# A change to a kernel

A Trainium2 kernel in Tile. Each change is traced through the code before it is run; then its result is given, and at the end why.

## The inputs

From the reference program:

~~~python
D_MODEL = 1024
BATCH = 1
SEQ = 512
DEPTH = 1
CHUNK = 128
SGU_WIDTH = D_MODEL
SGU_GROUPS = 4
SGU_GROUP_DIM = SGU_WIDTH // SGU_GROUPS
RET_HEADS = 4
RET_QK_DIM = 256
RET_V_DIM = 256
RET_WIDTH = RET_HEADS * RET_V_DIM
D_FF = 2816
ROPE_BASE = 10000.0
NORM_EPS = 1e-6
IN_WIDTHS = (SGU_WIDTH, SGU_WIDTH, RET_HEADS * RET_QK_DIM, RET_HEADS * RET_QK_DIM,
             RET_WIDTH, RET_WIDTH, D_MODEL, D_MODEL)
IN_WIDTH = sum(IN_WIDTHS)
kernel_name = "hybrid_sgu_retention_macaron_block"
_drawn_inputs = setup_inputs
def setup_inputs(seed: int = 0) -> dict:
    key = jax.random.key(seed)
    ks = jax.random.split(key, 24)
    L, D = DEPTH, D_MODEL
    def nrm(k, shape, scale):
        return jax.random.normal(k, shape, jnp.float32) * scale
    base_logit = jnp.log(2.0 ** (5.0 + jnp.arange(RET_HEADS, dtype=jnp.float32)) - 1.0)
    return {
        "x": nrm(ks[0], (BATCH, SEQ, D), 1.0),
        "ffn1_norm": 1.0 + nrm(ks[1], (L, D), 0.02),
        "ffn1_w_gate": nrm(ks[2], (L, D, D_FF), D ** -0.5),
        "ffn1_w_up": nrm(ks[3], (L, D, D_FF), D ** -0.5),
        "ffn1_w_down": nrm(ks[4], (L, D_FF, D), D_FF ** -0.5),
        "mix_norm": 1.0 + nrm(ks[5], (L, D), 0.02),
        "w_in": nrm(ks[6], (L, D, IN_WIDTH), D ** -0.5),
        "b_in": nrm(ks[7], (L, IN_WIDTH), 0.02),
        "sgu_norm_g": 1.0 + nrm(ks[8], (L, SGU_WIDTH), 0.02),
        "sgu_norm_b": nrm(ks[9], (L, SGU_WIDTH), 0.02),
        "sgu_w_s": nrm(ks[10], (L, SGU_GROUPS, CHUNK, CHUNK), CHUNK ** -0.5),
        "sgu_b_s": 1.0 + nrm(ks[11], (L, SGU_GROUPS, CHUNK), 0.1),
        "ret_decay_logit": jnp.broadcast_to(base_logit, (L, 2, RET_HEADS)) + nrm(ks[12], (L, 2, RET_HEADS), 0.05),
        "w_branch_a": nrm(ks[13], (L, SGU_WIDTH, D), SGU_WIDTH ** -0.5),
        "w_branch_b": nrm(ks[14], (L, RET_WIDTH, D), RET_WIDTH ** -0.5),
        "w_out": nrm(ks[15], (L, D, D), D ** -0.5),
        "ffn2_norm": 1.0 + nrm(ks[16], (L, D), 0.02),
        "ffn2_w_gate": nrm(ks[17], (L, D, D_FF), D ** -0.5),
        "ffn2_w_up": nrm(ks[18], (L, D, D_FF), D ** -0.5),
        "ffn2_w_down": nrm(ks[19], (L, D_FF, D), D_FF ** -0.5),
        "final_norm": 1.0 + nrm(ks[20], (D,), 0.02),
    }
def setup_inputs(seed=0):
    import zlib
    import numpy as np
    out = dict(_drawn_inputs(seed))
    spreads = {}
    factors = {'ffn1_norm': 5.317,
     'mix_norm': 3.243,
     'b_in': 3.532,
     'sgu_norm_g': 71.14,
     'sgu_norm_b': 65.517,
     'ffn2_norm': 31.209,
     'final_norm': 25.865,
     'sgu_b_s': 12.9,
     'ret_decay_logit': 4.048}
    for name, (base, spread) in spreads.items():
        noise = np.random.default_rng([zlib.crc32(name.encode()), seed]).standard_normal(out[name].shape)
        drawn = base * np.exp(spread * noise) if base else spread * noise
        out[name] = __import__('jax').numpy.asarray(drawn.astype(out[name].dtype))
    for name, factor in factors.items():
        out[name] = (out[name] * factor).astype(out[name].dtype)
    return out
~~~

## The kernel

This version passes the check below.

~~~python
from contextlib import ExitStack
import numpy as np
import concourse.bass as bass
import concourse.tile as tile
from concourse import mybir
from concourse._compat import with_exitstack
F32 = mybir.dt.float32
F32R = mybir.dt.float32r
BF16 = mybir.dt.bfloat16
AF = mybir.ActivationFunctionType
ALU = mybir.AluOpType
P = 128
WARM = 9
S = 512
D = 1024
KT = D // P
DFF = 2816
NF = DFF // P
HEADS = 4
NT = S // P
CHUNK = 128
GROUPS = 4
EPS = 1e-6
ENGINES = {mybir.EngineType.PE, mybir.EngineType.SP, mybir.EngineType.Activation, mybir.EngineType.DVE, mybir.EngineType.Pool}
EW = S + 3 * P
OFF_U, OFF_V, OFF_Q, OFF_K, OFF_VR, OFF_G, OFF_GA, OFF_GB = (i * 1024 for i in range(8))
C_G1, C_GM, C_G2, C_GF, C_B = 0, 8, 16, 24, 32
C_N = 96
R_BV, R_BVR, R_SG, R_SB, R_BS, R_DEC = 0, 1024, 2048, 3072, 4096, 4608
R_N = 4616
@with_exitstack
def block_kernel(ctx, tc, xT, wg1, wu1, wd1, w_in, wa, wb, wo, wg2, wu2, wd2, cols_d, rows_d, ws_d, cos_d, sin_d, out):
    nc = tc.nc
    act = ctx.enter_context(tc.tile_pool(name="act", bufs=60))
    wp = ctx.enter_context(tc.tile_pool(name="wp", bufs=2))
    sc = ctx.enter_context(tc.tile_pool(name="sc", bufs=6))
    sm = ctx.enter_context(tc.tile_pool(name="sm", bufs=2))
    const = ctx.enter_context(tc.tile_pool(name="const", bufs=1))
    ps = ctx.enter_context(tc.tile_pool(name="ps", bufs=8, space=bass.MemoryType.PSUM))
    dram = ctx.enter_context(tc.tile_pool(name="dram", bufs=1, space=bass.MemoryType.DRAM))
    def A(name, dt=F32R):
        return act.tile([P, S], dt, tag="act", name=name)
    def T(name):
        return sc.tile([P, S], F32, tag="t", name=name)
    def PS(name):
        return ps.tile([P, S], F32, tag="ps", name=name)
    cols = const.tile([P, C_N], F32, name="cols")
    ones = const.tile([P, P], F32, name="ones")
    nc.vector.memset(ones, 1.0)
    ones_r = const.tile([P, P], F32R, name="ones_r")
    nc.vector.tensor_copy(ones_r, ones)
    ident = const.tile([P, P], F32, name="ident")
    nc.gpsimd.memset(ident, 0.0)
    nc.gpsimd.affine_select(out=ident, in_=ident, compare_op=ALU.not_equal, fill=1.0, base=0,
                            pattern=[[-1, P]], channel_multiplier=1)
    neghalf = const.tile([P, NT], F32, name="neghalf")
    nc.vector.memset(neghalf, -0.5)
    def split(src, name, lo_pool=None):
        hi = A(name + "_hi")
        nc.scalar.copy(hi, src)
        lo = A(name + "_lo") if lo_pool is None else lo_pool.tile([P, S], F32R, tag="lo", name=name + "_lo")
        nc.vector.tensor_tensor(out=lo, in0=src, in1=hi.bitcast(F32), op=ALU.subtract)
        return hi, lo
    def load_w(w, k0, nk, c0, nc_, name):
        raw = wp.tile([P, nk, nc_], F32, tag="raw", name=name + "_raw")
        nc.sync.dma_start(
            out=raw, in_=w[k0 * P:(k0 + nk) * P, c0:c0 + nc_].rearrange("(k p) c -> p k c", p=P))
        hi = wp.tile([P, nk, nc_], F32R, tag="whi", name=name + "_whi")
        nc.scalar.copy(hi, raw)
        lo = wp.tile([P, nk, nc_], F32R, tag="wlo", name=name + "_wlo")
        nc.vector.tensor_tensor(out=lo, in0=raw, in1=hi.bitcast(F32), op=ALU.subtract)
        return hi, lo
    def mm3(o, lhi, llo, rhi, rlo, first, last):
        nc.tensor.matmul(o, lhi, rhi, start=first, stop=False)
        nc.tensor.matmul(o, lhi, rlo, start=False, stop=False)
        nc.tensor.matmul(o, llo, rhi, start=False, stop=last)
    def proj(o, wt, j, acts, first=True, last=True):
        whi, wlo = wt
        n = len(acts)
        for k, (hi, lo) in enumerate(acts):
            mm3(o, whi[:, k, j * P:(j + 1) * P], wlo[:, k, j * P:(j + 1) * P], hi, lo,
                first and k == 0, last and k == n - 1)
    class Norm:
        def __init__(self, name):
            self.name, self.acc = name, None
        def add(self, src):
            sq = T(self.name + "_sq")
            self.ins = [nc.scalar.activation(sq, src, AF.Square).ins]
            if self.acc is not None:
                self.ins.append(nc.vector.tensor_tensor(out=sq, in0=sq, in1=self.acc, op=ALU.add).ins)
            self.acc = sq
        def behind(self):
            stack = ExitStack()
            for ins in self.ins:
                stack.enter_context(tc.issue_after(ins))
            return stack
        def stats(self, n):
            pt = PS(self.name + "_pss")
            pv = pt[:, 0:2 * NT].rearrange("p (j two) -> p j two", two=2)
            for j in range(NT):
                nc.tensor.matmul(pv[:, j, :], self.acc[:, j * P:(j + 1) * P], ones[:, 0:2], start=True, stop=True)
            var = sm.tile([P, NT], F32, tag="var", name=self.name + "_var")
            nc.vector.tensor_scalar(out=var, in0=pv[:, :, 0], scalar1=1.0 / n, scalar2=EPS, op0=ALU.mult, op1=ALU.add)
            tok = sm.tile([P, NT], F32, tag="tok", name=self.name + "_tok")
            nc.gpsimd.tensor_tensor(out=tok, in0=var, in1=neghalf, op=ALU.pow)
            tok_hi = sm.tile([P, NT], F32R, tag="tok_hi", name=self.name + "_tok_hi")
            nc.vector.tensor_copy(tok_hi, tok)
            tok_lo = sm.tile([P, NT], F32, tag="tok_lo", name=self.name + "_tok_lo")
            nc.vector.tensor_tensor(out=tok_lo, in0=tok, in1=tok_hi.bitcast(F32), op=ALU.subtract)
            self.diag = []
            for part, t in (("hi", tok_hi.bitcast(F32)), ("lo", tok_lo)):
                dg = A(self.name + "_diag_" + part)
                nc.vector.tensor_tensor(
                    out=dg.rearrange("p (j i) -> p j i", i=P),
                    in0=ident.unsqueeze(1).broadcast_to([P, NT, P]),
                    in1=t.unsqueeze(2).broadcast_to([P, NT, P]), op=ALU.mult)
                self.diag.append(dg)
            return tok
        def spread(self):
            pb = PS(self.name + "_pbc")
            nc.tensor.matmul(pb, ones_r, self.diag[0], start=True, stop=False)
            nc.tensor.matmul(pb, ones_r, self.diag[1], start=False, stop=True)
            return pb
        def spread_sb(self):
            bc = A(self.name + "_bc", F32)
            nc.scalar.copy(bc, self.spread())
            return bc
    def scaled_split(x, col, name):
        g = cols[:, col:col + 1]
        hi = A(name + "_hi")
        nc.scalar.activation(hi, x, AF.Copy, scale=g)
        lo = A(name + "_lo")
        nc.vector.scalar_tensor_tensor(out=lo, in0=x, scalar=g, in1=hi.bitcast(F32), op0=ALU.mult, op1=ALU.subtract)
        return hi, lo
    started = []
    def ffn(tag, x, h, norm, wg, wu, wd, on_x, first=None, last=None, last_weights=None, aside=None):
        bc = None
        hidden = {}
        chunks = [(0, 8), (8, 8), (16, 6)]
        def weights(p):
            wgt = load_w(wg, 0, KT, p * 256, 256, f"{tag}g{p}")
            with norm.behind() if p == 0 else ExitStack():
                return wgt, load_w(wu, 0, KT, p * 256, 256, f"{tag}u{p}")
        def gate_up(p, wt):
            nonlocal bc
            pss = []
            for j in range(2):
                pg = PS(f"{tag}pg")
                proj(pg, wt[0], j, h)
                if bc is None and j == 0:
                    norm.stats(D)
                pu = PS(f"{tag}pu")
                proj(pu, wt[1], j, h)
                pss.append((pg, pu))
                if bc is None:
                    bc = norm.spread_sb()
            return pss
        def evacuate(p, pss):
            for j, (pg, pu) in enumerate(pss):
                tgt = T(f"{tag}tg")
                nc.vector.tensor_tensor(out=tgt, in0=pg, in1=bc, op=ALU.mult)
                nc.scalar.activation(tgt, tgt, AF.Silu)
                tut = T(f"{tag}tu")
                nc.vector.tensor_tensor(out=tut, in0=pu, in1=bc, op=ALU.mult)
                nc.vector.tensor_tensor(out=tut, in0=tut, in1=tgt, op=ALU.mult)
                hidden[2 * p + j] = split(tut, f"{tag}hid")
        def down(c):
            f0, nf = chunks[c]
            acts = [hidden.pop(f0 + i) for i in range(nf)]
            for mp in range(4):
                wt = load_w(wd, f0, nf, mp * 256, 256, f"{tag}d{c}_{mp}")
                pd = [PS(f"{tag}pd") for _ in range(2)]
                for j in range(2):
                    proj(pd[j], wt, j, acts[:-2], last=False)
                for j in range(2):
                    whi, wlo = wt
                    for i, (hi, lo) in enumerate(acts[-2:]):
                        k = nf - 2 + i
                        mm3(pd[j], whi[:, k, j * P:(j + 1) * P], wlo[:, k, j * P:(j + 1) * P], hi, lo, False, i == 1)
                for j in range(2):
                    m = 2 * mp + j
                    nc.vector.scalar_tensor_tensor(out=x[m], in0=pd[j], scalar=0.5, in1=x[m], op0=ALU.mult, op1=ALU.add)
                    if c == len(chunks) - 1:
                        on_x(m)
        p0 = 0
        if first is not None:
            with tc.manual_schedule(engines=ENGINES):
                pss0 = first([(PS(f"{tag}pg"), PS(f"{tag}pu")) for _ in range(2)])
                wt = weights(1)
                for k in range(KT):
                    norm.add(x[k])
                pss = gate_up(1, wt)
                for eng in (mybir.EngineType.SP, mybir.EngineType.Activation, mybir.EngineType.DVE):
                    started.append([i for i in nc.cur_bb.bb.instructions if i.engine == eng][-1])
            evacuate(0, pss0)
            evacuate(1, pss)
            p0 = 2
        for p in range(p0, NF // 2):
            wt = weights(p)
            if last is not None and p == NF // 2 - 1:
                last_w = last_weights(wd, *chunks[2])
            evacuate(p, gate_up(p, wt))
            if p == 4:
                down(0)
            if p == 6 and aside is not None:
                aside()
            if p == 8:
                down(1)
        if last is None:
            down(2)
        else:
            f0, nf = chunks[2]
            last(last_w, [hidden.pop(f0 + i) for i in range(nf)])
    x = [A(f"x{k}", F32) for k in range(KT)]
    h = []
    norm = Norm("n1")
    def first(pss):
        warm = T("warm")
        nc.vector.memset(warm[:, 0:S // 2], 0.0)
        nc.scalar.activation(neghalf, neghalf, AF.Silu)
        nc.vector.memset(neghalf, -0.5)
        pw = PS("warm")
        for _ in range(WARM):
            nc.tensor.matmul(pw, warm[:, 0:P // 2].bitcast(BF16), warm[:, 0:S // 2].bitcast(BF16), start=True, stop=True)
        for k in range(KT):
            nc.sync.dma_start(out=x[k], in_=xT[k * P:(k + 1) * P, :])
            if k == 0:
                nc.sync.dma_start(out=cols, in_=cols_d)
            raw = A("first_raw", F32)
            for i, w in enumerate((wg1, wu1)):
                nc.sync.dma_start(out=raw[:, 256 * i:256 * (i + 1)], in_=w[k * P:(k + 1) * P, 0:256])
            h.append(scaled_split(x[k], C_G1 + k, "h1"))
            whi, wlo = split(raw, "first")
            for j in range(2):
                for i in range(2):
                    js = slice(256 * i + j * P, 256 * i + (j + 1) * P)
                    mm3(pss[j][i], whi[:, js], wlo[:, js], *h[k], k == 0, k == KT - 1)
        return pss
    h2, norm2 = [], Norm("n2")
    x_dram = dram.tile([D, S], F32, name="x_dram")
    def on_x1(m):
        h2.append(scaled_split(x[m], C_GM + m, "h2"))
        norm2.add(x[m])
        nc.sync.dma_start(out=x_dram[m * P:(m + 1) * P, :], in_=x[m])
    hctx = ExitStack()
    hp = hctx.enter_context(tc.tile_pool(name="hp", bufs=1))
    cos = hp.tile([P, S], F32, name="cos")
    sin = hp.tile([P, S], F32, name="sin")
    bvr = hp.tile([P, D], F32, name="bvr")
    E = [hp.tile([P, EW], F32, name=f"E{hd}") for hd in range(HEADS)]
    def tables():
        with tc.issue_after(started[0]), tc.issue_after(started[1]), tc.issue_after(started[2]):
            nc.sync.dma_start(out=cos, in_=cos_d)
            nc.sync.dma_start(out=sin, in_=sin_d)
            nc.sync.dma_start(out=bvr, in_=rows_d[:, R_BVR:R_BVR + D].partition_broadcast(P))
            dec = hp.tile([P, 8], F32, name="dec")
            nc.sync.dma_start(out=dec, in_=rows_d[:, R_DEC:R_DEC + 8].partition_broadcast(P))
            lg = hp.tile([P, 8], F32, name="lg")
            e = hp.tile([P, 8], F32, name="lg_e")
            s1 = hp.tile([P, 8], F32, name="lg_s")
            s2 = hp.tile([P, 8], F32, name="lg_s2")
            pl = hp.tile([P, 8], F32, name="lg_p")
            nc.vector.scalar_tensor_tensor(out=e, in0=dec, scalar=-1.0, in1=dec, op0=ALU.mult, op1=ALU.min)
            nc.scalar.activation(e, e, AF.Exp)
            nc.vector.tensor_scalar(out=s1, in0=e, scalar1=2.0, scalar2=None, op0=ALU.add)
            nc.vector.reciprocal(out=s1, in_=s1)
            nc.vector.tensor_tensor(out=s1, in0=s1, in1=e, op=ALU.mult)
            nc.vector.tensor_tensor(out=s2, in0=s1, in1=s1, op=ALU.mult)
            nc.vector.memset(pl, 0.0)
            for n in range(17, 1, -2):
                nc.vector.scalar_tensor_tensor(out=pl, in0=pl, scalar=1.0 / n, in1=s2, op0=ALU.add, op1=ALU.mult)
            nc.vector.scalar_tensor_tensor(out=pl, in0=pl, scalar=1.0, in1=s1, op0=ALU.add, op1=ALU.mult)
            nc.vector.tensor_scalar(out=lg, in0=dec, scalar1=0.0, scalar2=None, op0=ALU.min)
            nc.vector.scalar_tensor_tensor(out=lg, in0=pl, scalar=-2.0, in1=lg, op0=ALU.mult, op1=ALU.add)
            dd = wp.tile([P, 2, EW], F32, tag="raw", name="dd")
            dlt, dneg = dd[:, 0, :], dd[:, 1, :]
            nc.gpsimd.iota(dlt, pattern=[[1, EW]], base=-3 * P, channel_multiplier=-1, allow_small_or_imprecise_dtypes=True)
            nc.vector.tensor_scalar(out=dneg, in0=dlt, scalar1=-1.0, scalar2=0.0, op0=ALU.mult, op1=ALU.max)
            nc.vector.tensor_scalar(out=dlt, in0=dlt, scalar1=0.0, scalar2=None, op0=ALU.max)
            for hd in range(HEADS):
                t = E[hd]
                nc.vector.tensor_scalar(out=t, in0=dlt, scalar1=lg[:, hd:hd + 1], scalar2=None, op0=ALU.mult)
                nc.vector.scalar_tensor_tensor(out=t, in0=dneg, scalar=lg[:, 4 + hd:5 + hd], in1=t, op0=ALU.mult, op1=ALU.add)
                nc.scalar.activation(t, t, AF.Exp)
    ffn("a", x, h, norm, wg1, wu1, wd1, on_x1, first, aside=tables)
    del h, x
    def bias(col):
        return cols[:, C_B + col // P:C_B + col // P + 1]
    def tok_proj(o, wt, j0, nk, j, k0, first, last):
        whi, wlo = wt
        for i in range(nk):
            k = k0 + i
            hi, lo = h2[k][0][:, j * P:(j + 1) * P], h2[k][1][:, j * P:(j + 1) * P]
            mm3(o, hi, lo, whi[:, i, :], wlo[:, i, :], first and i == 0, last and i == nk - 1)
    def tok_block(col, name, between=None):
        pv = [PS(name) for _ in range(NT)]
        for half in range(2):
            wt = load_w(w_in, 4 * half, 4, col, 512, f"{name}{half}")
            for j in range(NT):
                tok_proj(pv[j], wt, 0, 4, j, 4 * half, half == 0, half == 1)
            if half == 0 and between is not None:
                between()
        return pv
    a, r = [], []
    q0 = load_w(w_in, 0, KT, OFF_Q, 256, "q0")
    with hctx:
        bc = tok = None
        def v_pair(hp_):
            pv = tok_block(OFF_VR + 512 * hp_, "pv")
            out_ = []
            for j in range(NT):
                t = T("vt")
                nc.vector.scalar_tensor_tensor(out=t, in0=pv[j], scalar=tok[:, j:j + 1],
                                               in1=bvr[:, 512 * hp_:512 * hp_ + 512], op0=ALU.mult, op1=ALU.add)
                out_.append(split(t, "v"))
            return out_
        def rot(off, hd, name, between=None, wt=None):
            nonlocal bc
            col = off + 256 * hd
            if wt is None:
                wt = load_w(w_in, 0, KT, col, 256, f"{name}{hd}")
            tt = []
            for j in range(2):
                pq = PS(name)
                proj(pq, wt, j, h2)
                tt.append(pq)
                if j == 0 and between is not None:
                    between()
            if bc is None:
                bc = norm2.spread_sb()
            for j in range(2):
                t = T(name + "t")
                nc.vector.tensor_tensor(out=t, in0=tt[j], in1=bc, op=ALU.mult)
                tt[j] = t
            b1, b2 = bias(col), bias(col + P)
            res = []
            for j in range(2):
                c1, c2, op = (cos, sin, ALU.subtract) if j == 0 else (sin, cos, ALU.add)
                q1 = T(name + "c")
                nc.vector.scalar_tensor_tensor(out=q1, in0=tt[0], scalar=b1, in1=c1, op0=ALU.add, op1=ALU.mult)
                q2 = T(name + "s")
                nc.vector.scalar_tensor_tensor(out=q2, in0=tt[1], scalar=b2, in1=c2, op0=ALU.add, op1=ALU.mult)
                nc.vector.tensor_tensor(out=q1, in0=q1, in1=q2, op=op)
                res.append(split(q1, name))
            return res
        def scores(hd, q, k):
            pt = []
            for m in range(NT):
                po = PS("psc")
                ms = slice(m * P, (m + 1) * P)
                for d in range(2):
                    mm3(po, k[d][0][:, ms], k[d][1][:, ms], q[d][0], q[d][1], d == 0, d == 1)
                t = T("pt")
                o = 3 * P - P * m
                nc.vector.scalar_tensor_tensor(out=t, in0=po, scalar=1.0 / 16, in1=E[hd][:, o:o + S],
                                               op0=ALU.mult, op1=ALU.mult)
                pt.append(split(t, "pt"))
            return pt
        def gate_r(hd, st=None):
            col = OFF_G + 256 * hd
            wt = load_w(w_in, 0, KT, col, 256, f"g{hd}")
            res = []
            for j in range(2):
                pg = PS("pg")
                proj(pg, wt, j, h2)
                if j == 0 and st is not None:
                    r_out(st)
                t = A("g", F32)
                nc.vector.tensor_tensor(out=t, in0=pg, in1=bc, op=ALU.mult)
                nc.scalar.activation(t, t, AF.Silu, bias=bias(col + P * j))
                res.append(t)
            return res
        def pv_mm(hd, v, pt, g):
            hv = 256 * (hd % 2)
            nrm = Norm("nr")
            pr = []
            for d in range(2):
                po = PS("pr")
                vs = slice(hv + P * d, hv + P * d + P)
                for m in range(NT):
                    mm3(po, v[m][0][:, vs], v[m][1][:, vs], pt[m][0], pt[m][1], m == 0, m == NT - 1)
                nrm.add(po)
                pr.append(po)
            return nrm, pr, g
        def r_out(st):
            nrm, pr, g = st
            rbc = nrm.spread_sb()
            for d in range(2):
                t = T("rt")
                nc.vector.tensor_tensor(out=t, in0=pr[d], in1=rbc, op=ALU.mult)
                nc.vector.tensor_tensor(out=t, in0=t, in1=g[d], op=ALU.mult)
                r.append(split(t, "r"))
        def stats2():
            nonlocal tok
            tok = norm2.stats(D)
        st = v = None
        for hd in range(HEADS):
            if hd == 0:
                q = rot(OFF_Q, hd, "q", stats2, q0)
            else:
                q = rot(OFF_Q, hd, "q")
            if hd == 0:
                with norm2.behind():
                    k0 = load_w(w_in, 0, KT, OFF_K, 256, "k0")
                k = rot(OFF_K, hd, "k", wt=k0)
            else:
                k = rot(OFF_K, hd, "k")
            if hd > 0:
                st = pv_mm(hd - 1, v, pt, g)
            if hd % 2 == 0:
                v = v_pair(hd // 2)
            pt = scores(hd, q, k)
            if hd > 0:
                st[0].stats(256)
            g = gate_r(hd, st)
        del q, k
    with ExitStack() as sctx:
        gp = sctx.enter_context(tc.tile_pool(name="gp", bufs=1))
        ws = gp.tile([P, GROUPS, CHUNK], F32, name="ws")
        nc.sync.dma_start(out=ws, in_=ws_d)
        rows = {}
        for nm, off, n in (("bv", R_BV, D), ("bs", R_BS, 512)):
            t = gp.tile([P, n], F32, name=nm)
            nc.sync.dma_start(out=t, in_=rows_d[:, off:off + n].partition_broadcast(P))
            rows[nm] = t
        vv = [[None, None] for _ in range(NT)]
        stats = gp.tile([P, NT, 2, nc.vector.BN_STATS_DIM], F32, name="stats")
        for half in range(2):
            pv = tok_block(OFF_V + 512 * half, "pva", (lambda: last_st[0].stats(256)) if half == 1 else None)
            if half == 0:
                last_st = pv_mm(HEADS - 1, v, pt, g)
                del v, pt, g
            else:
                r_out(last_st)
            for j in range(NT):
                t = A("va", F32)
                nc.vector.scalar_tensor_tensor(out=t, in0=pv[j], scalar=tok[:, j:j + 1],
                                               in1=rows["bv"][:, 512 * half:512 * half + 512],
                                               op0=ALU.mult, op1=ALU.add)
                nc.scalar.activation(t, t, AF.Gelu)
                nc.vector.bn_stats(out=stats[:, j, half, :], in_=t)
                vv[j][half] = t
        sg = gp.tile([P, D], F32, name="sg")
        nc.sync.dma_start(out=sg, in_=rows_d[:, R_SG:R_SG + D].partition_broadcast(P))
        sb = gp.tile([P, D], F32, name="sb")
        nc.sync.dma_start(out=sb, in_=rows_d[:, R_SB:R_SB + D].partition_broadcast(P))
        mv = gp.tile([P, NT, 2], F32, name="mv")
        for j in range(NT):
            nc.vector.bn_aggr(out=mv[:, j, :], in_=stats[:, j])
        vr = gp.tile([P, NT], F32, name="vr")
        nc.vector.tensor_scalar(out=vr, in0=mv[:, :, 1], scalar1=EPS, scalar2=None, op0=ALU.add)
        nc.gpsimd.tensor_tensor(out=vr, in0=vr, in1=neghalf, op=ALU.pow)
        def v_norm(half):
            hs = slice(512 * half, 512 * half + 512)
            for j in range(NT):
                t = vv[j][half]
                nc.vector.tensor_scalar(out=t, in0=t, scalar1=mv[:, j, 0:1], scalar2=vr[:, j:j + 1],
                                        op0=ALU.subtract, op1=ALU.mult)
                nc.vector.tensor_tensor(out=t, in0=t, in1=sg[:, hs], op=ALU.mult)
                nc.vector.tensor_tensor(out=t, in0=t, in1=sb[:, hs], op=ALU.add)
        us = {}
        def u_pair(p):
            wt = load_w(w_in, 0, KT, OFF_U + 256 * p, 256, f"u{p}")
            for j in range(2):
                i = 2 * p + j
                pu = PS("pu")
                proj(pu, wt, j, h2)
                t = A("ut", F32)
                nc.vector.tensor_tensor(out=t, in0=pu, in1=bc, op=ALU.mult)
                nc.scalar.activation(t, t, AF.Gelu, bias=bias(OFF_U + P * i))
                us[i] = t
        def s_pair(p):
            for j in range(2):
                i = 2 * p + j
                g_ = i // 2
                po = PS("psg")
                for n in range(NT):
                    nc.tensor.matmul(po[:, n * CHUNK:(n + 1) * CHUNK],
                                     vv[n][i // 4][:, (i % 4) * P:(i % 4 + 1) * P], ws[:, g_, :],
                                     start=True, stop=True)
                t = T("st")
                nc.vector.tensor_tensor(
                    out=t.rearrange("p (n c) -> p n c", c=CHUNK),
                    in0=po.rearrange("p (n c) -> p n c", c=CHUNK),
                    in1=rows["bs"][:, g_ * CHUNK:(g_ + 1) * CHUNK].unsqueeze(1).broadcast_to([P, NT, CHUNK]),
                    op=ALU.add)
                nc.vector.tensor_tensor(out=t, in0=t, in1=us.pop(i), op=ALU.mult)
                a.append(split(t, "a"))
        u_pair(0)
        v_norm(0)
        u_pair(1)
        u_pair(2)
        s_pair(0)
        v_norm(1)
        s_pair(1)
        u_pair(3)
        s_pair(2)
        s_pair(3)
    mix = []
    for mp in range(4):
        tga = load_w(w_in, 0, KT, OFF_GA + 256 * mp, 256, f"ga{mp}")
        tgb = load_w(w_in, 0, KT, OFF_GB + 256 * mp, 256, f"gb{mp}")
        gates = []
        for off, wt in ((OFF_GA, tga), (OFF_GB, tgb)):
            for j in range(2):
                pg = PS("pgt")
                proj(pg, wt, j, h2)
                t = T("gt")
                nc.vector.tensor_tensor(out=t, in0=pg, in1=bc, op=ALU.mult)
                nc.scalar.activation(t, t, AF.Sigmoid, bias=bias(off + P * (2 * mp + j)))
                gates.append(t)
        ta = load_w(wa, 0, KT, 256 * mp, 256, f"wa{mp}")
        pas = []
        for j in range(2):
            pa = PS("pa")
            proj(pa, ta, j, a)
            nc.vector.tensor_tensor(out=gates[j], in0=pa, in1=gates[j], op=ALU.mult)
        tb = load_w(wb, 0, KT, 256 * mp, 256, f"wb{mp}")
        for j in range(2):
            pb = PS("pb")
            proj(pb, tb, j, r)
            nc.vector.tensor_tensor(out=gates[2 + j], in0=pb, in1=gates[2 + j], op=ALU.mult)
            nc.vector.tensor_tensor(out=gates[j], in0=gates[j], in1=gates[2 + j], op=ALU.add)
            mix.append(split(gates[j], "mix"))
    del a, r, h2
    x = []
    for k in range(KT):
        t = A(f"xb{k}", F32)
        nc.sync.dma_start(out=t, in_=x_dram[k * P:(k + 1) * P, :])
        x.append(t)
    h3, norm3 = [], Norm("n3")
    for mp in range(4):
        wt = load_w(wo, 0, KT, 256 * mp, 256, f"wo{mp}")
        for j in range(2):
            m = 2 * mp + j
            po = PS("po")
            proj(po, wt, j, mix)
            nc.vector.tensor_tensor(out=x[m], in0=po, in1=x[m], op=ALU.add)
            h3.append(scaled_split(x[m], C_G2 + m, "h3"))
            norm3.add(x[m])
    del mix
    lp = ctx.enter_context(tc.tile_pool(name="lp", bufs=6))
    def last_weights(wd, f0, nf):
        w = {}
        for cp in range(2):
            for k0 in range(0, nf, 3):
                raw = wp.tile([P, 3, 512], F32, tag="raw", name="last_raw")
                nc.sync.dma_start(out=raw, in_=wd[(f0 + k0) * P:(f0 + k0 + 3) * P, 512 * cp:512 * cp + 512].rearrange(
                    "(k p) c -> p k c", p=P))
                for i in range(3):
                    w[cp, k0 + i] = split(raw[:, i, :], "last", lp if cp else None)
        return w
    def last(w, acts):
        nf = len(acts)
        HS = S // 2
        nt = NT // 2
        class Half:
            def __init__(self, half):
                self.hs = slice(half * HS, (half + 1) * HS)
                self.acc = T("n4_acc")[:, 0:HS]
                self.sqs = [self.acc]
                self.xg = wp.tile([P, KT, HS], F32, tag="raw", name="n4_xg")
            def down(self, ms, split_k=True):
                pd = {m: PS("bpd")[:, 0:HS] for m in ms}
                for ks in (range(nf - 2), range(nf - 2, nf)) if split_k else (range(nf),):
                    for m in ms:
                        cs = slice((m % 4) * P, (m % 4 + 1) * P)
                        for k in ks:
                            whi, wlo = w[m // 4, k]
                            mm3(pd[m], whi[:, cs], wlo[:, cs], acts[k][0][:, self.hs], acts[k][1][:, self.hs],
                                k == 0, k == nf - 1)
                for m in ms:
                    xm = x[m][:, self.hs]
                    nc.vector.scalar_tensor_tensor(out=xm, in0=pd[m], scalar=0.5, in1=xm, op0=ALU.mult, op1=ALU.add)
                    if m == 0:
                        nc.scalar.activation(self.acc, xm, AF.Square)
                    else:
                        sq = T("n4_sq")[:, 0:HS]
                        nc.scalar.activation(sq, xm, AF.Square)
                        if m < KT - 2:
                            nc.vector.tensor_tensor(out=self.acc, in0=self.acc, in1=sq, op=ALU.add)
                        else:
                            self.sqs.append(sq)
                    nc.scalar.activation(self.xg[:, m, :], xm, AF.Copy, scale=cols[:, C_GF + m:C_GF + m + 1])
            def stats(self):
                pt = PS("n4_pss")
                pv = pt[:, 0:2 * nt].rearrange("p (j two) -> p j two", two=2)
                for j in range(nt):
                    js = slice(j * P, (j + 1) * P)
                    for i, sq in enumerate(self.sqs):
                        nc.tensor.matmul(pv[:, j, :], sq[:, js], ones[:, 0:2], start=i == 0, stop=i == 2)
                var = sm.tile([P, NT], F32, tag="var", name="n4_var")[:, 0:nt]
                nc.vector.tensor_scalar(out=var, in0=pv[:, :, 0], scalar1=1.0 / D, scalar2=EPS,
                                        op0=ALU.mult, op1=ALU.add)
                tok = sm.tile([P, NT], F32, tag="tok", name="n4_tok")[:, 0:nt]
                nc.gpsimd.tensor_tensor(out=tok, in0=var, in1=neghalf[:, 0:nt], op=ALU.pow)
                self.diag = T("n4_diag")[:, 0:HS]
                nc.vector.tensor_tensor(
                    out=self.diag.rearrange("p (j i) -> p j i", i=P), in0=ident.unsqueeze(1).broadcast_to([P, nt, P]),
                    in1=tok.unsqueeze(2).broadcast_to([P, nt, P]), op=ALU.mult)
            def store(self):
                pb = PS("n4_pbc")[:, 0:HS]
                nc.tensor.matmul(pb, ones, self.diag, start=True, stop=True)
                for m in range(0, KT, 2):
                    y = self.xg[:, m:m + 2, :]
                    nc.vector.tensor_tensor(out=y, in0=y, in1=pb.unsqueeze(1).broadcast_to([P, 2, HS]), op=ALU.mult)
                    nc.sync.dma_start(out=out[m * P:(m + 2) * P, self.hs].rearrange("(k p) c -> p k c", p=P), in_=y)
        with tc.manual_schedule(engines=ENGINES):
            h0, h1 = Half(0), Half(1)
            h0.down(range(0, 4))
            for m in range(4, KT, 2):
                h0.down(range(m, m + 2))
            h1.down(range(0, 2))
            h0.stats()
            h1.down(range(2, 4))
            h0.store()
            h1.down(range(4, 6))
            h1.down(range(6, 8), False)
            h1.stats()
            h1.store()
    ffn("b", x, h3, norm3, wg2, wu2, wd2, None, last=last, last_weights=last_weights)
def _tables():
    d = 256
    theta = (np.float32(10000.0) ** (-np.arange(0, d, 2, dtype=np.float32) / np.float32(d))).astype(np.float32)
    ang = (np.arange(S, dtype=np.float32)[:, None] * theta[None, :]).astype(np.float32)
    return np.ascontiguousarray(np.cos(ang).T), np.ascontiguousarray(np.sin(ang).T)
def kernel(x, ffn1_norm, ffn1_w_gate, ffn1_w_up, ffn1_w_down, mix_norm, w_in, b_in,
           sgu_norm_g, sgu_norm_b, sgu_w_s, sgu_b_s, ret_decay_logit,
           w_branch_a, w_branch_b, w_out, ffn2_norm, ffn2_w_gate, ffn2_w_up, ffn2_w_down,
           final_norm):
    import concourse.bacc as bacc
    from concourse.bass_utils import run_bass_kernel_spmd as run
    c = np.ascontiguousarray
    def col(v):
        return np.asarray(v).reshape(-1, P).T
    cos, sin = _tables()
    arrays = {
        "xT": c(np.asarray(x)[0].T),
        "wg1": c(ffn1_w_gate[0]), "wu1": c(ffn1_w_up[0]), "wd1": c(ffn1_w_down[0]),
        "w_in": c(w_in[0]), "wa": c(w_branch_a[0]), "wb": c(w_branch_b[0]), "wo": c(w_out[0]),
        "wg2": c(ffn2_w_gate[0]), "wu2": c(ffn2_w_up[0]), "wd2": c(ffn2_w_down[0]),
        "cols": c(np.concatenate([col(ffn1_norm), col(mix_norm), col(ffn2_norm), col(final_norm), col(b_in)], axis=1)),
        "rows": c(np.concatenate([np.asarray(b_in)[0, OFF_V:OFF_V + D], np.asarray(b_in)[0, OFF_VR:OFF_VR + D],
                                  np.asarray(sgu_norm_g)[0], np.asarray(sgu_norm_b)[0],
                                  np.asarray(sgu_b_s)[0].reshape(-1), np.asarray(ret_decay_logit)[0].reshape(-1)]))[None],
        "ws": c(np.asarray(sgu_w_s)[0].transpose(2, 0, 1)),
        "cos": cos, "sin": sin,
    }
    nc = bacc.Bacc("TRN2", target_bir_lowering=False, num_devices=1)
    args = [nc.dram_tensor(f"in_{n}", a.shape, F32, kind="ExternalInput").ap() for n, a in arrays.items()]
    out = nc.dram_tensor("out_y", (D, S), F32, kind="ExternalOutput").ap()
    with tile.TileContext(nc) as tc:
        block_kernel(tc, *args, out)
    res = run(nc, [{f"in_{n}": np.asarray(a) for n, a in arrays.items()}], core_ids=[0])
    y = res.results[0]["out_y"]
    return c(y.T)[None]
~~~

## The check

Each version is built for the chip and then run in the instruction-level simulator with its race detector on. The run must end, and the outputs must be finite and agree with the reference within bounds. A version can fail by a data race, a semaphore race, a deadlock, NaN or inf, wrong values, a read of memory that it has not written, or a refusal by the build. The simulator fills memory that was never written with NaN and refuses most reads of bytes that still belong to an earlier tile. Tile gives a tile its slot at its first write; tiles of one tag take their slots in the order in which the code first writes them, while other ready work may be reordered; a deadlock over slots is found when the kernel is built.

## Change 1, to the kernel above

~~~diff
--- before.py
+++ after.py
@@ -31,8 +31,9 @@
 @with_exitstack
 def block_kernel(ctx, tc, xT, wg1, wu1, wd1, w_in, wa, wb, wo, wg2, wu2, wd2, cols_d, rows_d, ws_d, cos_d, sin_d, out):
     nc = tc.nc
-    act = ctx.enter_context(tc.tile_pool(name="act", bufs=60))
+    act = ctx.enter_context(tc.tile_pool(name="act", bufs=57))
     wp = ctx.enter_context(tc.tile_pool(name="wp", bufs=2))
+    wl = ctx.enter_context(tc.tile_pool(name="wl", bufs=3))
     sc = ctx.enter_context(tc.tile_pool(name="sc", bufs=6))
     sm = ctx.enter_context(tc.tile_pool(name="sm", bufs=2))
     const = ctx.enter_context(tc.tile_pool(name="const", bufs=1))
@@ -67,8 +68,10 @@
             out=raw, in_=w[k0 * P:(k0 + nk) * P, c0:c0 + nc_].rearrange("(k p) c -> p k c", p=P))
         hi = wp.tile([P, nk, nc_], F32R, tag="whi", name=name + "_whi")
         nc.scalar.copy(hi, raw)
-        lo = wp.tile([P, nk, nc_], F32R, tag="wlo", name=name + "_wlo")
-        nc.vector.tensor_tensor(out=lo, in0=raw, in1=hi.bitcast(F32), op=ALU.subtract)
+        lo = wl.tile([P, nk, nc_], F32R, tag="wlo", name=name + "_wlo")
+        nc.scalar.activation(lo, raw, AF.Copy, scale=-1.0)
+        nc.gpsimd.dma_start(out=lo, in_=w[k0 * P:(k0 + nk) * P, c0:c0 + nc_].rearrange("(k p) c -> p k c", p=P),
+                            accum_op=ALU.add)
         return hi, lo
     def mm3(o, lhi, llo, rhi, rlo, first, last):
         nc.tensor.matmul(o, lhi, rhi, start=first, stop=False)
~~~

### Trace

1. Hunks in order.
- Hunk 1: pool `act` goes from 60 to 57 slots (tag "act", [128,512], 2048 B per partition).
- Hunk 1: new pool `wl`, bufs=3, takes tag "wlo" from `wp` (2 slots).
- Hunk 2: in `load_w` the VectorE subtract is removed. ScalarE writes `lo` (F32R) from `raw` with scale -1; a GpSimd DMA then adds the DRAM weight slice into `lo` with `accum_op=ALU.add`.

2. SBUF space, bytes per partition. Largest `load_w` tile: [P,8,256] or [P,4,512], 8192 B. The "raw" tag also holds `dd` (2×896×4 = 7168), `last_raw` (6144), `n4_xg` (8192).
- Before: act 60×2048 = 122880; wp 3 tags × 2 × 8192 = 49152.
- After: act 57×2048 = 116736; wp 32768; wl 24576. Net +2048.
- Fixed pools: sc 12288; sm 4 tags × 2 × 32 = 256; const 384+512+512+512+32 = 1952. Base: 188576.
- With `hp`: cos 2048, sin 2048, bvr 4096, E 4×3584 = 14336, six small tiles 192: 22720, total 211296.
- With `gp`: 2048+4096+2048+4096+4096 = 16384, plus stats, mv, vr of a few hundred bytes: about 205300.
- With `lp`: 12288, total 200864.
- The Trainium skill's "SBUF — State Buffer" gives 224 KiB less 16 KiB descriptor scratch, about 208 KiB. The peak 211296 leaves about 1,500 B. It fits narrowly.

3. Do 57 "act" slots suffice? Live tiles are counted at the peaks.
- FFN a at p=4, before `down(0)`: x 8, h 16, bc 1, hidden 0..9 hi/lo 20: 45.
- p=8, before `down(1)`: hidden 8..17 = 20, again 45. `down(2)`: 8 + 12 + h2 growing to 16, below that.
- Retention, hd=2: h2 16, bc 1, r 4, q 4, k 4, old v 8, pt 8, g 2 = 47. `pv_mm` precedes `v_pair` and frees old v and pt; new v 8, pt 8 give about 47, diag and rbc add 3.
- Mix loop: h2 16, bc 1, a 16, r 16 = 49. `mix` adds 4 per trip: 53 after mp=0, 57 after mp=1, 61 after mp=2. This disagrees with the passing 60 slots.
- Resolution: `a.append(split(t,"a"))` runs 8 times (16 tiles), `r.append` 2 per head × 4 heads = 8 pairs (16 tiles), h2 8 pairs. In mp=2 the gate evacuations of mp=3 can run ahead only as far as "t" slots allow: six slots, four `gates` per trip. Running mp=3's gates early is the last read of `h2`. Six "t" slots allow only two of mp=3's four gates while the mp=2 gates wait. With 60 slots: 57 after mp=1; mix 4 takes 2 (59) and frees gates[0], while gates[2] and gates[3] free after their adds. mix 5 hi takes slot 60. Only gates[1] remains held, so all four mp=3 gates fit, `h2` and `bc` are released and mix 5 lo gets a slot. This needs mp=3's gate evacuations to be issued ahead, which Tile's reordering of ready work permits.
- With 57: all slots are full after mp=1. mix 4 hi waits; gates[0] and gates[1] of mp=2 stay held, gates[2] and gates[3] free after their adds. Four "t" slots are free, so mp=3's gates can still proceed. Weights ga3, gb3 follow wb2 in tag order, and wa2, wb2 are released without needing "act". Even the matmuls alone into PSUM release `h2`. No certain deadlock; the count closes narrowly.

4. Legality of the new DMA. The Trainium skill's "DMA: Bandwidth & Descriptors" confines accumulate and cast (a float32r destination casts) to GpSimd; the line uses `nc.gpsimd`. Whether cast and accumulate may be combined, the Trainium skill does not say. Descriptors for a [P,8,256] load: 128×8 runs of 1 KiB.

5. Ordering. The activation writes all of `lo` first, so the accumulate reads written bytes. The DMA reads and writes the tile `lo`, and the matmuls in `mm3` read it; Tile tracks these accesses. The page warns that an accumulate beside another access loses data; both other accessors are dependency-ordered on that tile. The removed VectorE op carried only raw/hi → lo waits; `hi` is still ordered to the matmuls directly.

6. Values. Old `lo = raw - hi`. New `lo = round_f32r(-raw) + w`. `nc.scalar.copy(hi, raw)` rounds on the same engine to the same dtype; for a sign-symmetric rounding, round(-raw) = -hi, so `lo = w - hi`, the same residual, from the same slice and rearrange. If the accumulate rounded `w` to float32r before adding, `lo` would be 0 and the `llo, rhi` term in `proj` would be lost; the printed lines do not show this order.

7. Manual schedule. `weights(1)` now places Pool DMAs inside `manual_schedule`; Pool is in `ENGINES`. The later `pow` in `norm.stats` queues behind two DMAs that wait only on ScalarE copies of `raw`. No cycle. "wlo" tiles g1, u1 occupy 2 of 3 slots.

8. Weighing. No fault is certain. Possible, in order met: build refusal of the casting accumulate or of space (about 1,500 B margin), slot deadlock in the mix loop, lost residual. The riskiest new access is the accumulate into `lo`, closed by `nc.scalar.activation(lo, raw, AF.Copy, scale=-1.0)` writing it first. The forecast is a pass with moderate confidence.

Verdict before the run: it passes the check (chance of passing: 52 in 100).

### Result

The version passed the check. It also gave the right result on a Trainium2 chip.

## Why change 1 passed

A near version deadlocked:

~~~text
DeadlockException: Deadlock detected!
Tile a_lo_4803 (needed by I-4804, InstTensorTensor from kernel.py::62) is waiting for a slot of tag 'act' of pool 'act' (bufs=48); all of that tag's slots are held by a_hi_4642, a_hi_4654, a_hi_4678, a_hi_4690, a_hi_4765, a_hi_4777, a_hi_4789, a_hi_4801, a_lo_4644, a_lo_4656, a_lo_4680, a_lo_4692, a_lo_4767, a_lo_4779, a_lo_4791, h2_hi_2287, h2_hi_2295, h2_hi_2349, h2_hi_2358, h2_hi_2412, h2_hi_2421, h2_hi_2475, h2_hi_2484, h2_lo_2289, h2_lo_2297, h2_lo_2351, h2_lo_2360, h2_lo_2414, h2_lo_2423, h2_lo_2477, h2_lo_2486, n2_bc_2566, r_hi_3223, r_hi_3230, r_hi_3701, r_hi_3708, r_hi_4041, r_hi_4048 [cut]
[cut]
~~~

From that version to this one:

~~~diff
--- before.py
+++ after.py
@@ -32,6 +32,7 @@
 def block_kernel(ctx, tc, xT, wg1, wu1, wd1, w_in, wa, wb, wo, wg2, wu2, wd2, cols_d, rows_d, ws_d, cos_d, sin_d, out):
     nc = tc.nc
-    act = ctx.enter_context(tc.tile_pool(name="act", bufs=48))
-    wp = ctx.enter_context(tc.tile_pool(name="wp", bufs=3))
+    act = ctx.enter_context(tc.tile_pool(name="act", bufs=57))
+    wp = ctx.enter_context(tc.tile_pool(name="wp", bufs=2))
+    wl = ctx.enter_context(tc.tile_pool(name="wl", bufs=3))
     sc = ctx.enter_context(tc.tile_pool(name="sc", bufs=6))
     sm = ctx.enter_context(tc.tile_pool(name="sm", bufs=2))
@@ -68,5 +69,5 @@
         hi = wp.tile([P, nk, nc_], F32R, tag="whi", name=name + "_whi")
         nc.scalar.copy(hi, raw)
-        lo = wp.tile([P, nk, nc_], F32R, tag="wlo", name=name + "_wlo")
+        lo = wl.tile([P, nk, nc_], F32R, tag="wlo", name=name + "_wlo")
         nc.scalar.activation(lo, raw, AF.Copy, scale=-1.0)
         nc.gpsimd.dma_start(out=lo, in_=w[k0 * P:(k0 + nk) * P, c0:c0 + nc_].rearrange("(k p) c -> p k c", p=P),
~~~

The tightest place is the slot count of tag "act", set by `tc.tile_pool(name="act", bufs=57)`. The deciding rule comes from the code and the check: a tile holds its slot until its last reader, and tiles of one tag are first written in code order.

When `s_pair(3)` splits the last `a`, the live tiles are `h2` 16, `bc` 1, `r` 16 and `a` 16, which is 49. The near version had `bufs=48`. Its message shows `a_lo_4803` waiting, with 8 `a_hi`, 7 `a_lo`, 16 `h2` and `n2_bc_2566` among the holders. That is 32. Six `r_hi` tiles are printed before the cut, and the 16 `r` tiles that the code still holds at that point bring the count to 48. Their last readers stand in the mix loop, and `proj(pa, ta, j, a)` needs the waiting tile. That deadlock is found at build, so no program reaches a chip.

With 57 slots, `mix` fills the pool after mp=1 (49 + 8). The weights ga3 and gb3 follow wb2 in tag order and need no "act" slot. Their matmuls are the last readers of `h2` and free 16 slots. Against the near version, the nine extra slots (18432 bytes per partition) are paid for mostly by `wp` going from `bufs=3` to `bufs=2`, which saves one 8192-byte slot each of "raw" and "whi": the peak is 211296 of about 212,800 bytes per partition.

The accumulate into `lo` is preceded by `nc.scalar.activation(lo, raw, AF.Copy, scale=-1.0)`, which writes every byte first.

The trace in hindsight. Step 3 decided it: 49 live tiles, 57 after mp=1, `h2` freed by mp=3's matmuls.

One sentence there is false: "This needs mp=3's gate evacuations to be issued ahead". `h2` is last read by the matmuls of `proj(pg, wt, j, h2)`; the evacuations free `bc`. The step's end says so.

Step 3 left out hd=3 (51 tiles), the first split of `s_pair(3)` (16+1+16+4+1+14 = 52 in code order) and FFN b at p=10 (8+16+1+8+18 = 51 in code order, since `h3` is last read before the last two `hidden` pairs are written); all fit 57. The step 2 sums recount correctly.

Steps 4 and 6 left the casting accumulate open. The result settles that it builds, that space and slots suffice, and that values stay in bounds in the simulator and on the chip. The rounding order inside the DMA was not run separately.

To carry over. When a change lowers `bufs` of a shared tag to pay for another pool, count the tag's live tiles at each phase, and where the code-order count exceeds `bufs`, find a last reader that can run without a slot of that tag. For a new accumulating DMA, check that it is issued from GpSimd and that a full write of the tile precedes it.
